# A change to a kernel

A Trainium2 kernel in raw Bass. Each change is traced through the code before it is run; then its result is given, and at the end why.

## The inputs

From the reference program:

~~~python
D_MODEL = 1024
BATCH = 1
SEQ = 512
DEPTH = 1
D_G = D_MODEL // 4
N_GROUPS = 5
D_MIX = N_GROUPS * D_G
N_SUB = 4
HEAD_DIM = D_G // N_SUB
CONV_A = 3
CONV_D = 31
CHUNK = 128
POOL_WINDOWS = (2, 4, 8, 16)
MEM_LEN = 256
LN_EPS = 1e-5
DEEPNORM_ALPHA = (2.0 * DEPTH) ** 0.25
DEEPNORM_BETA = (8.0 * DEPTH) ** -0.25
SPLIT_SIZES = (D_G, D_G, D_G, D_G, D_G, D_G, D_G, D_G, D_G, D_MIX)
D_IN = sum(SPLIT_SIZES)
SPLIT_OFFSETS = tuple(int(o) for o in np.cumsum(SPLIT_SIZES)[:-1])
DEPTH_2 = 2
N_MIXERS = 2
N_MLSTM = (DEPTH_2 + 1) // 2
N_HGRN = DEPTH_2 // 2
CHUNK_2 = 64
M_HEADS = 8
M_DV = D_MODEL // M_HEADS
M_DQK = M_DV // 2
M_QK = M_HEADS * M_DQK
M_V = M_HEADS * M_DV
M_PROJ = 2 * M_QK + 2 * M_V + 2 * M_HEADS
CONV_K = 4
IGATE_CAP = 15.0
HG_EXPAND = 128
HG_HEADS = D_MODEL // HG_EXPAND
HG_DK = HG_EXPAND
HG_DV = D_MODEL // HG_HEADS
HG_PROJ = 2 * HG_HEADS * HG_DK + 2 * D_MODEL
D_FF = 2816
N_EXPERTS = 8
TOP_K = 2
D_FF_EXPERT = D_FF // 2
EPS = 1e-6
NEG = -1e30
def setup_inputs(seed=0):
    out = dict(first_inputs(seed))
    for name, value in second_inputs(seed + 1).items():
        if name != "x":
            out[name + "_2"] = value
    return out
def setup_inputs(seed=0):
    import zlib
    import numpy as np
    out = dict(_drawn_inputs(seed))
    spreads = {}
    factors = {'mem': 3.363,
     'sg_ln_g': 8.0,
     'sg_ln_b': 8.0,
     'sg_b': 4.582,
     'pool_scale': 3.612,
     'cc_dw_b': 8.0,
     'cc_ln_g': 6.406,
     'cc_ln_b': 6.761,
     'w_kv': 3.581,
     'norm1_w_2': 5.624,
     'norm2_w_2': 3.582,
     'final_norm_w_2': 8.894,
     'm_i_bias_2': 8.0,
     'm_conv_b_2': 55.938,
     'm_norm_w_2': 8.0,
     'h_norm_w_2': 8.0}
    for name, (base, spread) in spreads.items():
        noise = np.random.default_rng([zlib.crc32(name.encode()), seed]).standard_normal(out[name].shape)
        drawn = base * np.exp(spread * noise) if base else spread * noise
        out[name] = __import__('jax').numpy.asarray(drawn.astype(out[name].dtype))
    for name, factor in factors.items():
        out[name] = (out[name] * factor).astype(out[name].dtype)
    return out
~~~

## The kernel

This version passes the check below. Parts that the changes do not touch are left out, as marked.

~~~python
import itertools
from contextlib import ExitStack
import concourse.bass as bass
from concourse import mybir
F32 = mybir.dt.float32
U32 = mybir.dt.uint32
ALU = mybir.AluOpType
ACT = mybir.ActivationFunctionType
AX = mybir.AxisListType.X
P = 128
S = 512
ST = S // P
# ... lines 13 to 26 left out
BANKS = 4
# ... lines 28 to 45 left out
def columns(table):
    at, out = 0, {}
    for name, n in table:
        out[name] = (at, at + n)
        at += n
    return out, at
# ... lines 52 to 55 left out
        self.sem, self.n = sem, 0
# ... lines 57 to 65 left out
        self.uses, self.last, self.done = [0] * SLOTS, [0] * SLOTS, 0
    def place(self, n, kt, dram, order=None, base=0):
        plan = Plan()
        plan.order = order or list(range(n))
        plan.n, plan.kt, plan.dram, plan.base = n, kt, dram, base
        plan.done = self.done
        plan.uses = list(self.uses)
        plan.free = list(self.last)
# ... lines 74 to 86 left out
class Chip:
    def __init__(self, nc, ctx):
# ... lines 89 to 101 left out
        self.ones = sb("ones", [P, P])
# ... lines 103 to 130 left out
        self.ps = ctx.enter_context(nc.psum_tensor("banks", [P, 8, S], F32))
        self.loaded = [self.sem(f"slot{s}_loaded") for s in range(SLOTS)]
        self.blocks_done = self.sem("blocks_done")
        self.evac = self.sem("blocks_out")
        self.vlink, self.alink, self.glink = (Link(self.sem(n)) for n in ("dve_step", "act_step", "pool_step"))
# ... lines 136 to 157 left out
def load_first(m, sp, plan, last=SLOTS, first=0):
# ... lines 159 to 165 left out
    w = plan.kt * P
    def load(b, s):
        sp.wait_ge(m.blocks_done, b + (plan.done + 1 - SLOTS))
        sp.dma_start(m.ring[:, s, 0:w], plan.dram[b]).then_inc(m.loaded[s], 16)
    if plan.order != list(range(plan.n)):
        for b in range(SLOTS, plan.n):
            sp.wait_ge(m.blocks_done, b + (plan.done + 1 - SLOTS))
            s = plan.slot(b)
            sp.dma_start(m.ring[:, s, 0:w], plan.dram[plan.order[b]]).then_inc(m.loaded[s], 16)
        return
    turns = plan.n // SLOTS
    if turns > 1:
        with sp.Fori(1, turns) as i:
            for s in range(SLOTS):
                load(i * SLOTS + s, s)
    for b in range(max(turns, 1) * SLOTS, plan.n):
        load(b, b % SLOTS)
def product(m, pe, plan, block, loop=True, after=None, first=None):
    def one(b, s, use, block=block):
        pe.wait_ge(m.loaded[s], use * 16 + 16 * (plan.uses[s] + 1))
        out = b + (plan.done + 1 - BANKS)
        if not isinstance(out, int) or out > 0:
            pe.wait_ge(m.evac, out)
        block(m.ps[:, s % BANKS, :], m.ring[:, s, :]).then_inc(m.blocks_done, 1)
    turns = plan.n // SLOTS if loop else 0
    if turns and first:
        one(0, 0, 0, first)
        for b in range(1, SLOTS):
            one(b, b, 0)
    if turns > bool(first):
        with pe.Fori(int(bool(first)), turns) as i:
            for s in range(SLOTS):
                one(i * SLOTS + s, s, i)
    for b in range(turns * SLOTS, plan.n):
        one(b, b % SLOTS, b // SLOTS)
        if after:
            after(b)
def in_strips(m, out, weights, act, start, stop, skip=False):
    columns = weights.shape[1]
    for at in range(0, columns, m.strip):
# ... lines 206 to 211 stand in the diff
            if ready:
                ready(k)
            last = in_strips(m, bank[:, 0:act.shape[2]], w[:, rows(k, P)], act[:, k, :], k == 0, k == kt - 1)
        return last
    return block
def by_tokens(m, act, kt, tiles):
    def block(bank, w):
        for t in range(tiles):
            for k in range(kt):
                last = m.nc.tensor.matmul(bank[:, rows(t, P)], act[:, k, rows(t, P)], w[:, rows(k, P)],
                                          start=(k == 0), stop=(k == kt - 1))
        return last
    return block
HALF, HK = S // 2, KD // 2
LO, HI = slice(0, HALF), slice(HALF, S)
P1, P7, P6, P2, P5, P4, P3 = range(1, 8)
T1, T3, T2, T4 = range(1, 5)
S3, S1, S2, S4 = range(1, 5)
C11, C22, C21 = range(1, 4)
def multiply(m, out, n, lhs, rhs, onto=False):
    for k in range(n):
        last = in_strips(m, out, lhs(k), rhs(k), k == 0 and not onto, k == n - 1, onto)
    return last
def multiply_tokens(m, out, n, weights, act, onto=False):
    for t in range(2):
        for k in range(n):
            last = in_strips(m, out[:, rows(t, P)], act(k)[:, rows(t, P)], weights(k),
                             t == 0 and k == 0 and not onto, k == n - 1, onto or t > 0)
    return last
def combine_inputs(m, eng, engine, act, sums, base, only=None):
    a11, a12, a21, a22 = act[:, 0:HK, LO], act[:, HK:, LO], act[:, 0:HK, HI], act[:, HK:, HI]
    s1, s2, s3, s4 = sums
    made = lambda a, b, out, op, n: give(eng, engine.tensor_tensor(out, a, b, op), m.inputs, base + n)
    if only in (None, S3):
        made(a11, a21, s3, ALU.subtract, S3)
    if only in (None, S1):
        made(a21, a22, s1, ALU.add, S1)
    if only in (None, S2):
        made(s1, a11, s2, ALU.subtract, S2)
    if only in (None, S4):
        made(a12, s2, s4, ALU.subtract, S4)
class Pairs:
    def __init__(self, m, plan, first, n, act, sums, banks, by_pool, tokens=(), sets=None):
        self.m, self.plan, self.first, self.n, self.act, self.sums, self.banks = m, plan, first, n, act, sums, banks
# ... lines 256 to 294 left out
    def multiply(self, pe, n=1):
        for _ in range(n):
# ... lines 297 to 399 left out
        engine = m.nc.gpsimd if self.by_pool else m.nc.vector
# ... lines 401 to 420 left out
class Norm:
    def __init__(self, m, v, ones, sq, std, eps, centred, waits=True, bank=4):
# ... lines 423 to 426 left out
        self.v, self.ones, self.sq, self.std, self.eps, self.bank = v, ones, sq, std, eps, bank
# ... lines 428 to 434 left out
    def mean(self, m, pe):
        bank, nt = m.ps[:, self.bank, :], self.n
        for i in range(nt):
            last = m.nc.tensor.matmul(bank, self.ones, self.v[:, i, :], start=(i == 0), stop=(i == nt - 1))
        last.then_inc(m.norm_mean, 1)
    def var(self, m, pe):
        nt = self.n
        pe.wait_ge(m.norm_sq, self.k)
        bank = m.ps[:, self.bank + 1, :]
        for i in range(nt):
            last = in_strips(m, bank, self.ones, self.sq[:, i, :], i == 0, i == nt - 1)
# ... lines 446 to 484 left out
        self.bank = 6
# ... lines 486 to 498 left out
        for n, (part, sem, count) in enumerate(parts):
# ... lines 500 to 519 left out
    def scale_tiles(self, m, dve):
        dve.wait_ge(m.rms_spread, self.spread_n)
        for k in range(KD):
            m.nc.vector.scalar_tensor_tensor(m.HN[:, k, :], m.X[:, k, :], self.scale(k), m.ps[:, 7, :], ALU.mult,
                                             ALU.mult).then_inc(m.rms_half, 1)
    def shift_tiles(self, m, act):
        for k in range(KD):
            act.wait_ge(m.rms_half, self.scaled + k + 1)
            m.nc.scalar.activation(m.HN[:, k, :], m.HN[:, k, :], ACT.Identity,
                                   bias=self.shift(k)).then_inc(m.hn_ready, 1)
    def need(self, m, pe):
        return lambda k: pe.wait_ge(m.hn_ready, self.scaled + k + 1)
def give(eng, ins, sem, count, by=1):
    ins.then_inc(sem, by)
    eng.wait_ge(sem, count)
DA, DGT, XC, XA, BA, CA, V, U, Q, GATE = 0, 2, 4, 6, 8, 10, 12, 14, 16, 18
YA, YB, YC, YD, YE = 0, 2, 4, 6, 8
OUT_BEGUN, OUT_REST = (2, 3, 4), (5, 6, 7, 8, 9, 0, 1)
GATES = [GATE + j for j in (YB, YB + 1, YC, YC + 1, YD, YD + 1, YE, YE + 1, YA, YA + 1)]
IN_BLOCKS = [DA, DA + 1, DGT, DGT + 1, Q, Q + 1, V, V + 1, U, U + 1, XC, XC + 1, XA, XA + 1, BA, BA + 1, CA,
             CA + 1] + GATES
IN_HOST = [DA, DA + 1, DGT, DGT + 1, XC, XC + 1, XA, XA + 1, BA, BA + 1, CA, CA + 1, V, V + 1, U, U + 1, Q, Q + 1]
N_SMALL, N_LATER = 12 * 16, 2 * 16
GROUPS, FIRST_GROUPS, EARLY_GROUPS, FIRST_CHUNKS, FFN_CHUNKS = 12 * D // COND, 3, 5, 4, 3
def weigh(m, step, src, out, k):
    w = m.cond[:, k:k + 1]
    if k == 0:
        step(m.nc.vector.tensor_scalar(out, src, w, None, ALU.mult))
    else:
        step(m.nc.vector.scalar_tensor_tensor(out, src, w, out, ALU.mult, ALU.add))
def finish_conditioning(m, step, first, last, sums, scales):
    nc = m.nc
    step(nc.vector.tensor_tensor(m.mod[:, 8 * first:8 * last], sums, m.p("ada_b")[:, 8 * first:8 * last], ALU.add))
    for layer, half, w in scales:
        to = layer * 48 + half * 24 + 8
        step(nc.vector.tensor_scalar(m.mod[:, to:to + 8], m.mod[:, to:to + 8], 1.0, None, ALU.add))
        step(nc.vector.tensor_tensor(m.mod[:, to:to + 8], m.mod[:, to:to + 8], m.p(w, layer * 8, 8), ALU.mult))
def spread_group(m, sums, bank, c):
    for j in range(COND // P):
        for q in range(4):
# ... lines 560 to 565 stand in the diff
    wide = lambda t: t.rearrange("p a c -> p (a c)")
    early_chunk = [wide(t) for t in (A[:, 20:22, :], A[:, 22:24, :], W[:, 14:16, :], W[:, 16:18, :])]
    late_chunk = [wide(t) for t in (A[:, Q:Q + 2, :], A[:, XC:XC + 2, :], W[:, 14:16, :], W[:, 16:18, :])]
    chunk = lambda n: (early_chunk if n < KD else late_chunk)[n % FIRST_CHUNKS]
    sums = m.first_sums = wide(m.spare[:])
    kT, vm = A[:, 28, :].rearrange("p (j c) -> p j c", c=MEM), A[:, 29, :].rearrange("p (t c) -> p t c", c=DG)
    conv, pooled, pool_tmp = W[:, 10:12, :], W[:, 12:14, :], A[:, 18:20, :]
    h_in, v, u = A[:, DA:DA + 2, :], A[:, V:V + 2, :], A[:, U:U + 2, :]
    vT = A[:, 30:32, :].rearrange("p a (b c) -> p (a b) c", c=DG)
    by_mem = lambda t: t.rearrange("p a (b c) -> p (a b) c", c=MEM)
    prob = by_mem(A[:, 24:26, :]), by_mem(A[:, 22:24, :])
    prT = A[:, 26:28, :], A[:, 20:22, :]
    y = lambda j: W[:, j:j + 2, :]
    at = {name: b for b, name in enumerate(IN_BLOCKS)}
    out_of = lambda name: inn.done + at[name] + 1
    names = [IN_BLOCKS[2 * j:2 * j + 2] for j in range(inn.n // 2)]
    halves = lambda t: t.rearrange("p a (b c) -> p (a b) c", c=HALF)
    late_sets = lambda j: tuple(A[:, 28 + i, :].rearrange("p (k c) -> p k c", c=P) for i in range(4))
    last_pairs = len(names) - 2
    pairs = Pairs(m, inn, 0, len(names), m.X, [halves(m.HN[:, 2 * i:2 * i + 2, :]) for i in range(4)],
                  lambda j: tuple(ps[:, bank, 0:HALF] for bank in ((0, 1, 7), (7, 1, 0))[j % 2]), True)
    early = pairs.sets
    pairs.sets = lambda j: early(j) if j < last_pairs else (late_sets(j)[0], late_sets(j)[1:])
    tiles = lambda j: tuple(A[:, name, :] for name in names[j])
    norm_v = Norm(m, v, m.ones256[:], A[:, 2:4, :], A[:, 29, :], m.c("eps5"), True, waits=False, bank=2)
    norm_c = Norm(m, conv, m.ones256[:], A[:, 2:4, :], A[:, 28, :], m.c("eps5"), True, waits=False, bank=4)
    stat = lambda h, i: m.small[:, 16 * (h % 2) + 4 * i:16 * (h % 2) + 4 * i + 4]
    mx, nmx, rs, ri = ((lambda h, i=i: stat(h, i)) for i in range(4))
    m.memT = W[:, 14:18, :].rearrange("p a (b c) -> p (a b) c", c=MEM)
    m.s_mem, m.s_mem_rest, m.s_x, m.s_par, m.s_small, m.s_cond = (m.sem(n) for n in (
        "mem_loaded", "mem_rest_loaded", "x_loaded", "par_loaded", "small_loaded", "cond_ready"))
    chunk_in = m.chunk_in = [m.sem(f"cond_loaded{i}") for i in range(CHUNKS)]
    gated = m.sem("first_gated")
    m.chunk_used, m.acc_ready, m.acc_done = (m.sem("cond_" + n) for n in ("used", "summed", "out"))
    (made, multiplied, vt_out, conv_act, score, score_top, probs, probs_scaled, pt_ready, pt_out, pv_done, pv_out,
     masked) = (m.sem("first_" + n) for n in (
         "vector_results", "single_products", "v_turned_out", "conv_silu", "scores", "score_max", "exp", "probs",
         "probs_turned", "probs_turned_out", "attended", "attended_out", "masked"))
    CONV_SUMMED, V_NORMED, POOL_IN, GATING_USED, CONV_NORMED = range(1, 6)
    V_TURNED, GATING, POOLED, POINTWISE = range(1, 5)
    with nc.Block() as block:
        @block.sync
        def _(sp):
# ... lines 609 to 639 left out
                load_chunk(n)
            for b in range(SLOTS, inn.n):
                load(b)
                if b >= inn.n - SLOTS:
                    load_chunk(KD + b - (inn.n - SLOTS))
            for n in range(2 * KD, FIRST_GROUPS * KD):
                load_chunk(n)
            sp.wait_ge(m.blocks_done, inn.done + 2 * last_pairs)
            load_first(m, sp, out)
        @block.gpsimd
        def _(pool):
            step = m.glink.on(pool)
            for lo, j in ((0, 64), (64, 0)):
                step(nc.gpsimd.memset(m.plw[lo:lo + 64, :, j:j + 64], 0.0))
            for r in range(EXPERTS):
                step(nc.gpsimd.memset(m.rank_caps[:, r:r + 1], float(CAPS[r])))
                step(nc.gpsimd.memset(m.rank_first[:, r:r + 1], float(FIRST[r])))
                step(nc.gpsimd.memset(m.rank_at[:, r:r + 1], float(RANK_AT[r] - EXPERTS)))
            step(nc.gpsimd.memset(m.gates_w[:], 0.0))
            def tables():
                pool.wait_ge(m.s_small, N_SMALL)
                for h in range(4):
                    last = nc.gpsimd.tensor_tensor(m.sgw[:, h, :], m.sgw[:, h, :], m.c("tri"), ALU.mult)
                    give(pool, last, masked, h + 1)
                for j in range(2):
                    step(nc.gpsimd.tensor_copy(m.gates_w[:, :, 32 * j:32 * j + HEADS], m.gw[:, :, rows(j, HEADS)]))
            for which in (T1, T3, T2, T4):
                pairs.combine(pool, 0, which)
            for j in range(pairs.n):
                more = j + 1 < pairs.n
                if more:
                    pairs.combine(pool, j + 1, T1)
                    pairs.combine(pool, j + 1, T3)
                    pairs.combine(pool, j + 1, T2)
                pairs.add(pool, j, C11, tiles(j))
                if more:
                    pairs.combine(pool, j + 1, T4)
                pairs.add(pool, j, C22, tiles(j))
                pairs.add(pool, j, C21, tiles(j))
                if j == 1:
# ... lines 680 to 685 stand in the diff
                    pe.wait_ge(m.s_mem_rest, 16)
            keys, values = by_features(m, m.memT, KD), by_tokens(m, m.memT, KD, 2)
            turn = iter((by_features(m, m.memT, KD, mem_need), keys, values, values))
            product(m, pe, kv, lambda bank, w: next(turn)(bank, w))
            pe.wait_ge(m.s_x, 16)
            def scores(j):
                pe.wait_ge(m.evac, out_of(Q + 1))
                if j:
                    pe.wait_ge(pt_out, 2 * j)
                for t in range(ST):
                    for i in range(2):
                        lo = 64 * i
                        last = nc.tensor.matmul(ps[:, 2 + 2 * i + t // 2, rows(t % 2, MEM)],
                                                A[lo:lo + 64, Q + j, rows(t, P)], kT[lo:lo + 64, j, :], start=True,
                                                stop=True)
                last.then_inc(score, 1)
            def turn_probs(j):
                if j == 0:
                    pe.wait_ge(m.s_small, N_SMALL)
                for i in range(2):
                    pe.wait_ge(probs_scaled, 2 * j + i + 1)
                    for k in range(2):
                        for t in range(ST):
                            last = nc.tensor.transpose(ps[:, 2 + 2 * i + k, rows(t, P)], prob[i][:, t, rows(k, P)],
                                                       m.c("ident"))
                    last.then_inc(pt_ready, 1)
            def attend(j):
                pe.wait_ge(pt_out, 2 * j + 2)
                if j:
                    pe.wait_ge(pv_out, j)
                for k in range(2):
                    for i in range(2):
                        lo = 64 * i
                        last = nc.tensor.matmul(ps[lo:lo + 64, 6, :], vm[:, k, rows(2 * j + i, 64)], prT[i][:, k, :],
                                                start=(k == 0), stop=(k == 1))
                last.then_inc(pv_done, 1)
            def turn_values():
                pe.wait_ge(made, V_NORMED)
                pe.wait_ge(m.norm_std, norm_c.k)
                for c in range(ST):
# ... lines 726 to 797 left out
        def _(act):
# ... lines 799 to 916 left out
        def _(dve):
            step = m.vlink.on(dve)
# ... lines 919 to 954 left out
            for table, value in ((m.ones128, 1 / P), (m.ones256, 1 / DG), (m.ones1024, 1 / D), (m.ones, 1.0)):
# ... lines 956 to 1046 left out
def stage_out(m, a):
    nc, X, W, A, ps = m.nc, m.X, m.W, m.A, m.ps
    plan, m_in = m.plans["out"], m.plans["m_in"]
# ... lines 1050 to 1073 left out
    with nc.Block() as block:
        @block.sync
        def _(sp):
# ... lines 1077 to 1089 left out
        def _(pool):
# ... lines 1091 to 1100 left out
            pool.wait_ge(squared, 1)
            pool.sem_inc(added, 1)
            for i in range(1, KD - 1):
                pool.wait_ge(squared, i + 1)
                nc.gpsimd.tensor_tensor(sq_sum, sq_sum, sq[:, i % 2, :], ALU.add)
                give(pool, nc.gpsimd.tensor_tensor(gsq_sum, gsq_sum, gsq[:, i % 2, :], ALU.add), added, i + 1)
            pool.wait_ge(m.s_zero, 16 * (1 + PASSES))
        @block.tensor
        def _(pe):
            heads = W[:, 0:10, :]
            def piece(b, first, last):
                if first == 0 and b >= BANKS:
                    pe.wait_ge(m.evac, plan.done + b - BANKS + 1)
                out_piece(m, pe, plan, heads, b, range(first, last), 10)
            def stat_col(t, c, n=1):
                return ps[:, 5, 8 * t + c:8 * t + c + n]
            for k in OUT_REST:
                last = nc.tensor.matmul(ps[:, 0, :], m.ring[:, 0, rows(k, P)], heads[:, k, :], start=False,
                                        stop=(k == OUT_REST[-1]), skip_group_check=True)
            last.then_inc(m.blocks_done, 1)
            piece(1, 0, 9)
            pe.wait_ge(m.evac, plan.done + 1)
            nc.tensor.matmul(ps[:, 6, 0:3], m.ones1024[:], part, start=True, stop=True)
            piece(1, 9, 10)
            piece(2, 0, 5)
            pe.wait_ge(summed, 1)
            nc.tensor.matmul(mean, m.ones256[:], total, start=True, stop=True)
            piece(2, 5, 10)
            def spread_early(c):
                pe.wait_ge(m.acc_ready, c + 1)
                spread_group(m, sums[c - FIRST_GROUPS], 7, c).then_inc(m.acc_done, 1)
            piece(3, 0, 10)
            piece(4, 0, 5)
            spread_early(FIRST_GROUPS)
            piece(4, 5, 10)
            piece(5, 0, 10)
            piece(6, 0, 10)
            piece(KD - 1, 0, 3)
            spread_early(FIRST_GROUPS + 1)
            piece(KD - 1, 3, 5)
# ... lines 1141 to 1146 stand in the diff
                for t in range(ST):
                    nc.tensor.matmul(stat_col(t, c), acc[:, rows(t, P)], m.ones1024[:, 0:1], start=(c == 0 and t == 0),
                                     stop=False)
            pe.wait_ge(m.evac, plan.done + KD)
            for t in range(ST):
                nc.tensor.matmul(stat_col(t, 0, 3), X[:, KD - 1, rows(t, P)], last_cols, start=False, stop=False)
            pe.wait_ge(squared, KD)
            for t in range(ST):
                last = nc.tensor.matmul(stat_col(t, 3, 2), sq[:, (KD - 1) % 2, rows(t, P)], last_cols[:, 0:2],
                                        start=False, stop=(t == ST - 1))
            last.then_inc(stat, 1)
            def spread(bank, values):
                for t in range(ST):
# ... lines 1160 to 1165 stand in the diff
            pe.wait_ge(inverse, 2)
            spread(7, power).then_inc(m.rms_spread, 1)
        @block.vector
        def _(dve):
            step = m.vlink.on(dve)
            def conditioning(n):
                c, k = divmod(n, KD)
                dve.wait_ge(chunk_in[n % CHUNKS], 16 * (loaded_before + n // CHUNKS + 1))
                weigh(m, step, chunk[n % CHUNKS], sums[c], k)
                dve.sem_inc(m.chunk_used, 1)
                if k == KD - 1:
                    dve.sem_inc(m.acc_ready, 1)
            def accumulate(i):
                k = order[i]
                x = X[:, k, :]
                if i == 0:
                    step(nc.vector.tensor_scalar(xg_sum, x, g2[:, k:k + 1], None, ALU.mult))
                    step(nc.vector.tensor_scalar(xgb_sum, x, gb[:, k:k + 1], None, ALU.mult))
                    return
                step(nc.vector.tensor_tensor(x_sum, X[:, order[0], :] if i == 1 else x_sum, x, ALU.add))
                step(nc.vector.scalar_tensor_tensor(xg_sum, x, g2[:, k:k + 1], xg_sum, ALU.mult, ALU.add))
                last = nc.vector.scalar_tensor_tensor(xgb_sum, x, gb[:, k:k + 1], xgb_sum, ALU.mult, ALU.add)
                if i < KD - 2:
                    step(last)
                else:
                    give(dve, last, centred, 3)
            ln_g, ln_b = m.p("ln_g"), m.p("ln_b")
            step(nc.vector.tensor_tensor(g2, ln_g, ln_g, ALU.mult))
            step(nc.vector.tensor_tensor(gb, ln_g, ln_b, ALU.mult))
            step(nc.vector.tensor_tensor(b2, ln_b, ln_b, ALU.mult))
            step(nc.vector.tensor_scalar(minus_g, ln_g, -1.0, None, ALU.mult))
            step(nc.vector.memset(last_cols[:, 0:1], 1.0 / D))
            step(nc.vector.tensor_scalar(last_cols[:, 1:2], g2[:, KD - 1:KD], 1.0 / D, None, ALU.mult))
            step(nc.vector.tensor_scalar(last_cols[:, 2:3], gb[:, KD - 1:KD], 1.0 / D, None, ALU.mult))
            step(nc.vector.tensor_reduce(part, cols[:, 0:3 * KD].rearrange("p (v k) -> p v k", k=KD), AX, ALU.add))
            for n in range(begin):
                conditioning(n)
            for b in range(KD):
                x, bank = X[:, b, :], ps[:, b % BANKS, :]
                if b > 2:
# ... lines 1206 to 1249 left out
        def _(act):
# ... lines 1251 to 1274 left out
def ln_tile(m, dve, k):
    step, x = m.vlink.on(dve), m.X[:, k, :]
# ... lines 1277 to 1290 left out
M_BLOCKS = M_FIRST + [block for pair in M_PAIRS for block in pair]
# ... lines 1292 to 1295 left out
def out_piece(m, pe, plan, act_in, b, ks, kt=KD):
# ... lines 1297 to 1299 left out
    for k in ks:
        last = in_strips(m, m.ps[:, b % BANKS, :], m.ring[:, s, rows(k, P)], act_in[:, k, :], k == 0, k == kt - 1)
    if ks[-1] == kt - 1:
        last.then_inc(m.blocks_done, 1)
def add_to_residual(m, dve, plan, gate):
    for b in range(plan.n):
        dve.wait_ge(m.blocks_done, plan.done + b + 1)
        m.nc.vector.scalar_tensor_tensor(m.X[:, b, :], m.ps[:, b % BANKS, :], gate(b), m.X[:, b, :], ALU.mult,
# ... lines 1308 to 1310 left out
class Unnormed:
    def __init__(self, m, name, plan, norm, done, bank, at, bias_bank=5):
        self.plan, self.norm, self.done, self.bank, self.bias_bank = plan, norm, done, bank, bias_bank
        self.steps = m.sem(name + "_steps")
        self.w = m.ring[:, plan.slot(0), 0:D]
        self.bias = m.small[:, at:at + 1]
# ... lines 1317 to 1340 left out
def stage_m(m):
    nc, A, W, ps = m.nc, m.A, m.W, m.ps
    plan, out = m.plans["m_in"], m.plans["m_out"]
    norm_in, norm_out = m.norm_after["out"], m.norm_after["m_out"]
    unnormed = m.unnormed = Unnormed(m, "ffn_first", m.plans["ffn_up"], norm_out,
                                     lambda k: m.plans["m_out"].done + max(k, BANKS) + 1, 0, 62)
    at = {name: b for b, name in enumerate(M_BLOCKS)}
    out_of = lambda kind, h: plan.done + at[kind, h] + 1
# ... lines 1349 to 1363 left out
    tile_of = {"q": lambda h: raw(2 * h), "k": lambda h: raw(2 * h + 1), "v": lambda h: values[:, h, :], "o": o_tile}
    tiles = lambda j: tuple(tile_of[kind](h) for kind, h in M_PAIRS[j])
    begun = lambda h: M_AHEAD + sum(M_BESIDE[:h])
    beside = lambda h: [divmod(n, 7) for n in range(begun(h), begun(h + 1))]
    convolved = {h: M_PAIRS[3 * h // 2] for h in (0, 2, 4)}
    scores = (ps[:, 2, :], ps[:, 3, P:], ps[:, 4, 2 * P:], ps[:, 4, 0:P])
    gates, gate_in, gate_soft, floor_log, floor_out, conv_in, conv_out, c_ready, cT_ready, cT_out, row_out, \
        rows_stored, keys_added, edge, decay, score, prob_ready, counted, summed, head_out = (m.sem("m_" + n) for n in (
            "gates", "gate_rows", "gate_funcs", "floor_log", "floor_exp", "conv_in", "conv_out", "decay_row",
            "decay_turned", "decay_taken", "max_row", "rows_stored", "keys_added", "edge", "decay", "scores",
            "weights", "weight_sums", "values", "head_out"))
    max_in, floor_in = ([m.sem(f"m_{n}_in{i}") for i in range(2)] for n in ("max_rows", "floor_rows"))
    norms = [Norm(m, values[:, h:h + 1, :], m.ones128[:], W[:, 5:6, :], W[:, 10, :], m.c("eps6"), False, bank=6)
             for h in range(HEADS)]
    EARLY = 6
    with nc.Block() as block:
        @block.sync
        def _(sp):
            load_rest(m, sp, plan)
            load_first(m, sp, out)
            load_rest(m, sp, out)
            load_first(m, sp, m.plans["ffn_up"], SLOTS, SLOTS // 2)
            load_first(m, sp, m.plans["ffn_up"], SLOTS // 2)
        @block.tensor
        def _(pe):
            go = lambda n: pairs.multiply(pe, n)
            def totals(h):
                pe.wait_ge(prob_ready, h + 1)
                pe.wait_ge(m.evac, out_of("v", h))
                if h:
                    pe.wait_ge(m.norm_in, norms[h - 1].in_k)
                    pe.wait_ge(m.norm_std, norms[h - 1].k)
                else:
                    pe.wait_ge(cT_out, 1)
                for i in range(ST):
                    last = nc.tensor.matmul(ps[:, 7, i * P:], values[:, h, rows(i, P)], probs[h % 2][:, i, i * P:],
                                            start=(i == 0), stop=(i == ST - 1))
                last.then_inc(summed, 1)
                pe.wait_ge(keys_added, (ST - 1) * (h + 1))
                nc.tensor.matmul(ps[:, 6, 0:P], m.ones[:], probs[h % 2][:, 0, 0:P], start=True, stop=True)
# ... lines 1404 to 1409 stand in the diff
                last = nc.tensor.matmul(ps[0:32 + HEADS, 4, :], m.gates_w[:, k, :], m.HN[:, k, :], start=(k == 0),
                                        stop=(k == KD - 1))
                if k == KD - 1:
                    last.then_inc(gates, 1)
                last = nc.tensor.matmul(ps[:, 0, :], m.ring[:, 0, rows(k, P)], m.HN[:, k, :], start=(k == 0),
                                        stop=(k == KD - 1))
            last.then_inc(m.blocks_done, 1)
            pe.wait_ge(m.loaded[1], 16 * (plan.uses[1] + 1))
            by_features(m, m.HN, KD)(ps[:, 1, :], m.ring[:, 1, :]).then_inc(m.blocks_done, 1)
            go(7)
            pe.wait_ge(c_ready, 1)
            for t in range(ST):
                last = nc.tensor.transpose(ps[:, 6, rows(t, HEADS)], g["i"][:, rows(t, P)],
                                           m.c("ident")[0:HEADS, 0:HEADS])
            last.then_inc(cT_ready, 1)
            go(M_AHEAD - 7)
            for h in range(HEADS):
                lo = 64 * (h % 2)
                if h:
                    pe.wait_ge(prob_ready, h)
                pe.wait_ge(conv_out, 2 * (h // 2 + 1))
                for i in range(ST):
                    last = nc.tensor.matmul(scores[i], qk_tile("k", h // 2)[lo:lo + 64, rows(i, P)],
                                            qk_tile("q", h // 2)[lo:lo + 64, i * P:], start=True, stop=True)
                last.then_inc(score, 1)
                if h >= 2:
                    norms[h - 2].pe(m, pe)
                ahead = min(M_TOTALS, M_BESIDE[h])
                go(ahead)
                if h:
                    totals(h - 1)
                go(M_BESIDE[h] - ahead)
                if h == HEADS - 1:
# ... lines 1443 to 1449 stand in the diff
            out_piece(m, pe, out, values, 2, range(0, EARLY))
            norms[HEADS - 1].pe(m, pe)
            out_piece(m, pe, out, values, 3, range(0, EARLY))
            for b in range(4):
                for k in range(EARLY, HEADS):
                    pe.wait_ge(head_out, k + 1)
                    out_piece(m, pe, out, values, b, (k,))
            for b in range(4, out.n):
                pe.wait_ge(m.evac, out.done + b - BANKS + 1)
                if b == out.n - 2:
                    out_piece(m, pe, out, values, b, range(0, KD // 2))
                    unnormed.bias_of(m, pe)
                    out_piece(m, pe, out, values, b, range(KD // 2, KD))
                else:
                    out_piece(m, pe, out, values, b, range(KD))
            unnormed.product(m, pe, 0, 2)
            norm_out.stat_of_sums(m, pe)
            unnormed.product(m, pe, 2, UNNORMED)
            norm_out.spread(m, pe)
        @block.scalar
        def _(act):
            step = m.alink.on(act)
            def take(kind, h):
                act.wait_ge(m.blocks_done, out_of(kind, h))
                nc.scalar.activation(raw(convs.index((kind, h))), ps[:, at[kind, h], :], ACT.Copy).then_inc(m.evac, 1)
            def take_pair(j):
                kind, h = M_PAIRS[j][0]
                how = ACT.Sigmoid if kind == "o" else ACT.Copy
                a, b = tiles(j)
                act.wait_ge(m.added, pairs.added_no(j, C21))
                act.wait_ge(m.blocks_done, pairs.blocks_no(j))
                last = nc.scalar.activation(b[:, LO], pairs.banks(j)[0], how)
                if kind == "o":
                    step(last)
                    step(nc.scalar.activation(b[:, HI], b[:, HI], how))
                    last = nc.scalar.activation(a, a, how)
                last.then_inc(m.evac, 2)
            def keep(j, i):
                kind, h = M_PAIRS[j][0]
                if i + 1 == P2 and kind == "o" and h >= 4:
# ... lines 1490 to 1563 left out
        def _(pool):
# ... lines 1565 to 1621 left out
        def _(dve):
            step = m.vlink.on(dve)
# ... lines 1624 to 1715 left out
def stage_ffn(m):
    nc, A, W, X, HN, ps = m.nc, m.A, m.W, m.X, m.HN, m.ps
# ... lines 1718 to 1754 left out
    bank = lambda j, i: ps[:, 3 * (j % 2) + i, 0:HALF]
    with nc.Block() as block:
        @block.sync
        def _(sp):
# ... lines 1759 to 1779 left out
        def _(pe):
# ... lines 1781 to 1850 left out
        def _(act):
# ... lines 1852 to 1892 left out
        def _(pool):
# ... lines 1894 to 1928 left out
        def _(dve):
            step = m.vlink.on(dve)
# ... lines 1931 to 2005 left out
            for i in range(outs):
# ... lines 2007 to 2020 left out
                if i == 0:
                    at = 48 + 24
                    wide = lambda t: t.unsqueeze(2).broadcast_to([P, KD, EXPERTS])
                    step(nc.vector.tensor_tensor(m.rw_shifted[:], m.rw[:], wide(m.mod[:, at:at + 8]), ALU.mult))
                    step(nc.vector.tensor_tensor(m.rw_scaled[:], m.rw[:], wide(m.mod[:, at + 8:at + 16]), ALU.mult))
                    one = m.ones[:, 0:1].broadcast_to([P, CAP])
# ... lines 2027 to 2038 left out
H_BLOCKS = H_FIRST + [block for pair in H_PAIRS for block in pair] + list(H_LAST.values())
# ... lines 2040 to 2044 left out
def stage_h(m):
    m.strip = 64
    nc, A, W, ps = m.nc, m.A, m.W, m.ps
    plan, out = m.plans["h_in"], m.plans["h_out"]
    norm, norm_out = m.norm_after["ffn_down"], m.norm_after["h_out"]
    at = {name: b for b, name in enumerate(H_BLOCKS)}
    out_of = lambda kind, h: plan.done + at[kind, h] + 1
# ... lines 2052 to 2087 left out
    with nc.Block() as block:
        @block.sync
        def _(sp):
# ... lines 2091 to 2094 left out
        def _(pe):
            by_feature = by_features(m, m.HN, KD)
            def project(kind, h):
                b = at[kind, h]
# ... lines 2099 to 2173 left out
            for b in range(4, out.n):
                pe.wait_ge(m.evac, out.done + b - BANKS + 1)
# ... lines 2176 to 2182 left out
            for k in range(KD):
                last = in_strips(m, ps[:, 4, 0:EXPERTS], m.ones[:], m.rw_shifted[:, k, :], k == 0, k == KD - 1)
# ... lines 2185 to 2192 left out
        def _(act):
            step = m.alink.on(act)
            def take(kind, h):
                act.wait_ge(m.blocks_done, out_of(kind, h))
                bank = ps[:, at[kind, h] % 2, :]
# ... lines 2198 to 2323 left out
        def _(pool):
# ... lines 2325 to 2360 left out
        def _(dve):
            step = m.vlink.on(dve)
# ... lines 2363 to 2468 left out
def stage_moe(m, a):
    nc, A, W, ps = m.nc, m.A, m.W, m.ps
# ... lines 2471 to 2476 left out
    logits, l2, eq, one1, one2, both, place = (tok(i) for i in range(7))
# ... lines 2478 to 2484 left out
    top1, top2, at, slot1, slot2 = (col(i) for i in range(5))
# ... lines 2486 to 2495 left out
    done = m.stream.done
# ... lines 2497 to 2530 left out
    after = KD * ROWS + KE * CAP
    again = m.norm_after["late"]
    final.scale = again.scale = lambda k: m.p("final", k)
    final.bank = again.bank = 4
# ... lines 2535 to 2574 left out
    with nc.Block() as block:
        @block.gpsimd
        def _(pool):
# ... lines 2578 to 2612 left out
            def gather(table, at):
                for t in range(ST):
                    for j in range(2):
                        c = at + j * ST + t
                        nc.gpsimd.indirect_dma_start(
                            got[2 * t + j], None, table, bass.IndirectOffsetOnAxis(ap=m.table[:, c:c + 1], axis=0)
                        ).then_inc(got_sem[2 * t + j], 16)
            def late():
                pool.wait_ge(turned, PASSES * GATHERS - 1)
                for i in range(2):
                    pool.wait_ge(y_stored[i], PASSES * stored[i] - unstored[i])
                pool.sem_inc(order, 1)
                gather(m.d_result, late_at)
            passes(pool, body, between=[(added, 2 * KD + 1)], late=late)
        @block.sync
        def _(sp):
            sp.wait_ge(ids, 1)
            def body(p):
                with sp.Fori(0, EXPERTS) as r:
                    e = sp.value_load(m.table[0:1, bass.ds(r + (over_at + 1), 1)], min_val=0, max_val=EXPERTS - 1)
                    for b in range(total):
                        s = b % SLOTS
                        prev = b - SLOTS if b >= SLOTS else (used[s] - 1) * SLOTS + s - total
                        sp.wait_ge(m.blocks_done, p * per_pass + r * total + (done + prev + 1))
                        src = a["w_moe_up"][e * up + b] if b < up else a["w_moe_down"][e * down + (b - up)]
                        w = D if b < up else FFE
                        sp.dma_start(m.ring[:, s, 0:w], src).then_inc(m.loaded[s], 16)
            def store(norm):
                for k in range(KD):
                    sp.wait_ge(m.rms_half, norm.scaled + k + 1)
                    sp.dma_start(a["out"][:, k, :], m.HN[:, k, :]).then_inc(m.stored, 16)
            def late():
                store(again)
                sp.wait_ge(m.stored, 2 * 16 * KD)
            passes(sp, body, lambda: store(final), [(m.stored, 16 * KD)], late)
            sp.wait_ge(m.stored, 16 * KD)
        @block.tensor
        def _(pe):
            def turn_rows(t):
                if t >= 2:
                    pe.wait_ge(row_out, t - 1)
                for k in range(KD):
                    last = nc.tensor.transpose(ps[:, 2 * (t % 2) + k // 4, rows(k % 4, P)], m.X[:, k, rows(t, P)],
                                               m.c("ident"))
# ... lines 2657 to 2662 stand in the diff
                last = nc.tensor.matmul(ps[:, 5, (ST + 1 - n) * EXPERTS:(ST + 1) * EXPERTS], m.ones[:], both_of(n),
                                        start=False, stop=(n == 1))
            last.then_inc(placed, 1)
            turn_rows(2)
            turn_rows(3)
            def gather_first(k, t):
                last = nc.tensor.matmul(ps[:, x0_banks[k % len(x0_banks)], 0:CAP], x_rows[:, t, rows(k, P)],
# ... lines 2670 to 2675 stand in the diff
                for k in range(x0_first):
                    gather_first(k, t)
            for k in range(x0_first, KD):
                if k >= len(x0_banks):
                    pe.wait_ge(x0_out, k - len(x0_banks) + 1)
                for t in range(ST):
                    gather_first(k, t)
            def body(p):
                def turn(i):
                    pe.wait_ge(got_sem[i % BUFS], p * (16 * got_used[i % BUFS]) + 16 * (
                        i // BUFS + (i % BUFS > 0) + (not first_pass(p))))
                    if not first_pass(p) or i >= 3:
                        pe.wait_ge(turned_out, p * GATHERS + (i - 2))
                    for k in range(KD):
                        last = nc.tensor.transpose(ps[:, 4 + 2 * (i % 2) + k // 4, rows(k % 4, P)],
                                                   got[i % BUFS][:, rows(k, P)], m.c("ident"))
                    last.then_inc(turned, 1)
                def turn_result(r):
                    pe.wait_ge(m.evac, p * per_pass + (r * total + done + total))
                    pe.wait_ge(turned_out, p * GATHERS + (need[min(r + 1, EXPERTS - 1)] - 1))
                    for k in range(KD):
                        last = nc.tensor.transpose(ps[:, 4 + k // 4, rows(k % 4, P)], yT[:, k, 0:P], m.c("ident"))
                    width = tail_at[r] + CAPS[r] - P
                    for k in range(KD if closes_group(r) else 0):
                        last = nc.tensor.transpose(ps[0:width, 6 + k // 4, rows(k % 4, P)], tails[:, k, 0:width],
                                                   m.c("ident"))
                    last.then_inc(y_turned, 1)
                if not first_pass(p):
                    pe.wait_ge(y_copied, p * copies)
                    pe.sem_inc(order, 1)
                    for i in range(need[0]):
                        turn(i)
                for r in range(EXPERTS):
                    base, cap = r * total + done, CAPS[r]
                    m.strip = 64 if cap < P else P
                    if not (first_pass(p) and r == 0):
                        pe.wait_ge(turned_out, p * GATHERS + (need[r] - 1))
                    pe.sem_inc(order, 1)
                    closing = first_pass(p) and r == last_rank
                    if closing:
                        turn_slots()
                    for b in range(total):
# ... lines 2718 to 2731 left out
                        prev = b - BANKS if b >= BANKS else max(range(b, total, BANKS)) - total
                        pe.wait_ge(m.evac, p * per_pass + (base + prev + 1))
                        kt = KD if b < up else KE
                        for k in range(kt):
# ... lines 2736 to 2741 left out
                            out = ps[:, b % BANKS, 0:cap]
                            if b >= up and r >= turned_ranks:
                                w, act, out = act, w, ps[0:cap, b % BANKS, 0:P]
# ... lines 2745 to 2799 left out
        def _(act):
# ... lines 2801 to 2812 left out
            def body(p):
# ... lines 2814 to 2837 left out
                def result_rows(at, n):
                    return m.d_first[at:at + n, :] if first_pass(p) else m.d_result[bass.ds((p - 1) * ROWS + at, n), :]
# ... lines 2840 to 2846 left out
                for r in range(EXPERTS):
                    base, cap = r * total + done, CAPS[r]
                    closing = first_pass(p) and r == last_rank
                    for j in range(KE):
# ... lines 2851 to 2857 left out
                        nc.scalar.activation(silu_t[j % 2][:, 0:cap], ps[:, 2 * j % BANKS, 0:cap],
# ... lines 2859 to 2863 left out
                    for d in range(down - closing):
# ... lines 2865 to 2868 left out
                        if r < turned_ranks:
                            to = yT[:, d, 0:P]
                            nc.scalar.activation(tails[:, d, tail_at[r]:tail_at[r] + cap - P], ps[:, b % BANKS, P:cap],
# ... lines 2872 to 2876 left out
                        nc.scalar.activation(to, ps[0:min(cap, P), b % BANKS, 0:P], ACT.Copy).then_inc(m.evac, 1)
# ... lines 2878 to 2915 left out
        def _(dve):
            step = m.vlink.on(dve)
            def best(l, top, one):
# ... lines 2919 to 2921 left out
                step(nc.vector.tensor_reduce(at, eq, AX, ALU.min))
                step(nc.vector.tensor_tensor(one, over("iota"), wide(at), ALU.is_equal))
# ... lines 2924 to 3031 left out
            def body(p):
                for r in range(EXPERTS):
                    base, cap = r * total + done, CAPS[r]
                    closing = first_pass(p) and r == last_rank
                    for j in range(KE):
                        dve.wait_ge(silu, p * (KE * EXPERTS) + (r * KE + j + 1))
                        dve.wait_ge(m.blocks_done, p * per_pass + (base + 2 * j + 2))
                        nc.vector.tensor_tensor(hid[:, j, 0:cap], silu_t[j % 2][:, 0:cap],
                                                ps[:, (2 * j + 1) % BANKS, 0:cap], ALU.mult).then_inc(m.evac, 2)
                        if closing and 4 <= j < 4 + ST:
                            mix(j - 4, 1)
                    if closing:
# ... lines 3044 to 3048 left out
                        nc.vector.tensor_copy(rows_of(r)[:, rows(KD - 1, P)],
                                              ps[:, (total - 1) % BANKS, 0:P]).then_inc(m.evac, 1)
# ... lines 3051 to 3080 left out
def lay_out(np, i):
# ... lines 3082 to 3091 left out
    out["par"] = np.concatenate([by_tile(np, vectors[n]) if n in vectors else
                                 row(i["m_i_bias_2"] if n == "mi_b" else i["m_f_bias_2"]) for n, _ in PARAMS], 1)
    s, t = np.arange(P)[:, None], np.arange(P)[None, :]
    win = np.array([[2, 4], [8, 16]])[:, :, None].repeat(64, 2).reshape(2, P).T
    consts = {"ident": s == t, "tri": s <= t, "neg": np.where(s > t, -BIG, 0.0),
# ... lines 3097 to 3099 left out
              "iota": np.broadcast_to(np.arange(EXPERTS) - EXPERTS, (P, EXPERTS)), "one": np.ones((P, 1)),
              "before": s < t, "first_row": np.broadcast_to(np.arange(EXPERTS) * CAP, (P, EXPERTS)),
              "tok_id": s + P * np.arange(ST)[None, :]}
    out["cst"] = np.concatenate([consts[n].astype(np.float32) for n, _ in CONSTS], 1)
# ... lines 3104 to 3143 left out
~~~

## The check

Each version is built for the chip and then run in the instruction-level simulator with its race detector on. The run must end, and the outputs must be finite and agree with the reference within bounds. A version can fail by a data race, a semaphore race, a deadlock, NaN or inf, wrong values, a read of memory that it has not written, or a refusal by the build. The simulator fills memory that was never written with NaN and refuses most reads of bytes that still belong to an earlier tile.

## Change 1, to the kernel above

~~~diff
--- before.py
+++ after.py
@@ -206,6 +206,9 @@
         part = slice(at, min(at + m.strip, columns))
         last = m.nc.tensor.matmul(out[part], weights[:, part], act, start=start, stop=stop, skip_group_check=skip)
     return last
+def keep_busy(m, bank, n, at=0):
+    for _ in range(n):
+        m.nc.tensor.matmul(m.ps[:, bank, at:at + P], m.ones[:], m.ones[:], start=True, stop=True)
 def by_features(m, act, kt, ready=None):
     def block(bank, w):
         for k in range(kt):
@@ -560,6 +563,7 @@
             last = m.nc.tensor.matmul(m.ps[rows(q, 32), bank, c * 8 + j:c * 8 + j + 1], sums[:, rows(4 * j + q, 32)],
                                       m.ones[:, 0:1], start=True, stop=True)
     return last
+ONES_MADE = 4
 def stage_first(m, a):
     nc, A, W, ps = m.nc, m.A, m.W, m.ps
     kv, inn, out = m.plans["kv"], m.plans["in"], m.plans["out"]
@@ -680,6 +684,8 @@
                     tables()
         @block.tensor
         def _(pe):
+            pe.wait_ge(m.vlink.sem, ONES_MADE)
+            keep_busy(m, 0, 12)
             pe.wait_ge(m.s_mem, 16)
             def mem_need(k):
                 if k == KD // 2:
@@ -1141,6 +1147,8 @@
             for c, acc in enumerate((x_sum, xg_sum, xgb_sum, sq_sum, gsq_sum)):
                 piece(KD - 1, 5 + c, 6 + c)
                 if c == 0:
+                    pe.wait_ge(m.evac, plan.done + BANKS + 1)
+                    keep_busy(m, 0, 5)
                     pe.wait_ge(centred, 3)
                 if c == 3:
                     pe.wait_ge(added, KD - 1)
@@ -1160,6 +1168,7 @@
                     last = nc.tensor.transpose(ps[:, bank, rows(t, P)], values[:, t:t + 1].broadcast_to([P, P]),
                                                m.c("ident"))
                 return last
+            keep_busy(m, 0, 8)
             pe.wait_ge(inverse, 1)
             spread(2, inv)
             spread(3, shifted).then_inc(m.ln_rows, 1)
@@ -1404,6 +1413,7 @@
                 nc.tensor.matmul(ps[:, 6, P:], m.ones[:], key_sum[:, h % 2, :], start=True,
                                  stop=True).then_inc(counted, 1)
             need = norm_in.need(m, pe)
+            keep_busy(m, 0, 12)
             pe.wait_ge(m.loaded[0], 16 * (plan.uses[0] + 1))
             for k in range(KD):
                 need(k)
@@ -1443,7 +1453,9 @@
                     pe.wait_ge(head_out, EARLY)
                     pe.wait_ge(m.evac, plan.done + plan.n)
                     out_piece(m, pe, out, values, 0, range(0, EARLY))
+            keep_busy(m, 1, 5)
             norms[HEADS - 2].pe(m, pe)
+            keep_busy(m, 1, 8)
             totals(HEADS - 1)
             pe.wait_ge(m.evac, plan.done + plan.n)
             out_piece(m, pe, out, values, 1, range(0, EARLY))
@@ -2657,6 +2669,7 @@
                 last.then_inc(row_ready, 1)
             turn_rows(0)
             turn_rows(1)
+            keep_busy(m, 5, 5, 2 * P)
             pe.wait_ge(chosen, 1)
             nc.tensor.matmul(ps[:, 5, 0:(ST + 1) * EXPERTS], m.c("before"), both_of(ST + 1), start=True, stop=False)
             for n in range(ST, 0, -1):
@@ -2670,6 +2683,7 @@
                                         chosen_slot[:, t, :], start=(t == 0), stop=(t == ST - 1))
                 if t == ST - 1:
                     last.then_inc(x0_made, 1)
+            keep_busy(m, 5, 4, 2 * P)
             for t in range(ST):
                 pe.wait_ge(first_slots, t + 1)
                 pe.wait_ge(row_out, t + 1)
~~~

### Trace

1. The hunks, in order.
- H1: new `keep_busy(m, bank, n, at=0)`: n matmuls `ones.T @ ones` into `ps[:, bank, at:at + P]`, `start=True, stop=True`, no semaphore increment.
- H2: constant `ONES_MADE = 4`.
- H3: `stage_first`, PE: `pe.wait_ge(m.vlink.sem, ONES_MADE)`, then 12 fillers into bank 0, columns 0:128.
- H4: `stage_out`, PE, at `c == 0`: wait `m.evac >= plan.done + BANKS + 1`, then 5 fillers into bank 0.
- H5: `stage_out`, PE: 8 fillers into bank 0 before `wait_ge(inverse, 1)`.
- H6: `stage_m`, PE: 12 fillers into bank 0 at the start of the block.
- H7: `stage_m`, PE: 5 fillers into bank 1 before `norms[HEADS - 2].pe`, 8 more before `totals(HEADS - 1)`.
- H8: `stage_moe`, PE: 5 fillers into bank 5, columns 256:384, before `wait_ge(chosen, 1)`.
- H9: `stage_moe`, PE: 4 fillers into the same place before the `gather_first` loops.

2. H1, legality. The output is [128, 128] fp32, 512 bytes per partition, inside one 2 KiB bank for `at` = 0 and for `at` = 256 (columns 256:384 of 512). `m.ones = sb("ones", [P, P])` is in SBUF and serves as both operands; `totals` already uses `m.ones[:]` as the stationary operand, and `spread_group` uses `m.ones[:, 0:1]` as the moving one. Each filler opens and closes its own group. By the Trainium skill, "PSUM — Partial Sum Buffer", a `first_mm` matmul clears the written-bits of the whole bank on the quadrants it writes, here all four, and leaves other data in place. So each site raises two questions: is a group open in that bank, and can another engine still touch the bank.

3. H2 and H3, the read of `m.ones`. The DVE block begins `step = m.vlink.on(dve)` and later runs `for table, value in ((m.ones128, ...), (m.ones256, ...), (m.ones1024, ...), (m.ones, 1.0)):`. The table has four entries and `m.ones` is the fourth, which agrees with `ONES_MADE = 4` when these are the first four steps on `vlink`. Lines 919 to 954 and the loop body are left out, so the count of earlier steps cannot be formed. The printed lines show a wait on the right semaphore with a matching count. Bank 0 has no earlier user in this first stage. The first `kv` block, `one(0, 0, 0)`, writes `ps[:, 0, 0:256]` with `k == 0` as start, on the same engine after the fillers. The Trainium skill, "TensorE: Matmul & The Clock Gate", states that matmuls start and end in program order, so the real result overwrites the filler.

4. H4. Blocks use bank `b % 4`: b = 0 and b = 4 use bank 0, b = 7 uses bank 3. Does the filler hit block 4's result before it is read? Block b is evacuated when `evac` reaches `plan.done + b + 1`, as `piece` shows: for b = 4 it waits `plan.done + 4 - 4 + 1`, the evacuation of block 0. The new wait is `plan.done + 5`, the evacuation of block 4, the last user of bank 0. Can it be met? `piece(4, 5, 10)` incremented `blocks_done` earlier in the PE program. `piece(KD - 1, 0, 3)` already waited for `plan.done + 4`, and the passing code later waits for `plan.done + KD`. The DVE lines between evacuations 3 and 4 are partly left out; the printed ones wait on `chunk_in`, and the PE has already issued both `spread_early` calls. No printed wait depends on what follows the filler. The open group at this point is block 7 in bank 3, and the `stat_col` group starts afterwards in bank 5; bank 0 carries neither.

5. H5. By now PE has passed `wait_ge(m.evac, plan.done + KD)`, so all eight blocks are out of banks 0 to 3. The statistics DVE reads sit in bank 5; the following `spread` calls write banks 2, 3 and 7. Bank 0 holds nothing live in the printed lines, and the filler's neighbours on PE write other banks.

6. H6. The fillers are the first PE work of the `stage_m` block. The next write to bank 0 is `matmul(ps[:, 0, :], m.ring[:, 0, rows(k, P)], m.HN[:, k, :], start=(k == 0), ...)`, which at k = 0 has no `evac` wait: its guards are `loaded[0]` and `need(0)`. The last reader of bank 0 was the evacuation of block 4 in `stage_out`, ordered before PE by the `plan.done + KD` wait of step 5. The norm readers running at the start use banks 2, 3 and 7. At k = 0 the real matmul restarts the bank over all 512 columns.

7. H7. Bank 1 belongs to the pair products or projections of `m_in`; their bank map is left out. Is bank 1 free? The lines just before the hunk are `pe.wait_ge(head_out, EARLY)`, `pe.wait_ge(m.evac, plan.done + plan.n)`, `out_piece(m, pe, out, values, 0, range(0, EARLY))`, under `if h == HEADS - 1:`, the last trip, h = 7. That wait covers every evacuation of the plan, and it is the same count that guards the real write `out_piece(..., 1, range(0, EARLY))` after `totals`. Both filler runs therefore fall after the wait and before block 1's group opens with k = 0. The open group is block 0 in bank 0, k = 0 to 5, continued at k = 6, 7; the fillers clear bank 1's bits only. Scores use banks 2 to 4, `totals` 6 and 7, norms 7. Bank 1 is idle in this window.

8. H8. `turn_rows(0)` writes banks 0, 1 and `turn_rows(1)` banks 2, 3. The filler writes bank 5 before `wait_ge(chosen, 1)`. Could DVE read router logits from bank 5 before `chosen`? The printed router line in `stage_h` writes `ps[:, 4, 0:EXPERTS]`; the remaining router lines and DVE's first reads are left out. No printed line reads bank 5 here. The placement group starts afterwards with `start=True` on columns 0:40.

9. H9. The placement result in `ps[:, 5, 0:40]` is signalled by `placed`. The filler writes columns 256:384 with no wait between `last.then_inc(placed, 1)` and itself other than those of `turn_rows(2)` and `turn_rows(3)`: `row_out >= 1` and `row_out >= 2`. The first wait that follows the placement read, `pe.wait_ge(first_slots, t + 1)`, comes after the filler. The bytes are disjoint, so the data survives; only bits are cleared, and the group is closed at `stop=(n == 1)`. The Trainium skill, "PSUM — Partial Sum Buffer", warns that a PE write and another engine's read of one bank and quadrant collide even on disjoint columns. The filler covers all four quadrants. The reader of `placed` (DVE, lines 2924 to 3031) and the incrementer of `row_out` are left out. A `row_out >= 2` wait orders the filler after that reader only if the row copies are ordered after it; no printed line shows this. The printed lines give a PE write to bank 5 directly after the signal that releases a reader of bank 5, with nothing tying the two.

10. Weighing. H3 to H7 each close on a printed wait: `ONES_MADE`, `plan.done + BANKS + 1`, `plan.done + KD`, `plan.done + plan.n`. H8 has no printed reader. H9 stays open: the result in bank 5 must be read by another engine between `placed` and `first_slots`, and the four fillers land in that same interval with waits on `row_out` alone. No NaN, wrong value or deadlock follows from any step. The forecast is a PSUM bank conflict at H9, with a pass as the alternative should `row_out` happen to order the read.

Verdict before the run: it fails with a data race (chance of passing: 45 in 100).

### Result

The version failed with a data race.

~~~text
PsumBankConflict: PSUM bank conflict (core 0): DVE READ(banks) and the earlier PE WRITE(banks) both use PSUM bank 5, partitions 0-31, and nothing orders them: the earlier instruction is PE instruction #4687 and engine DVE is only synchronized with PE instructions through #4669.
Prior Instruction I-13787 :  PE Matmult out=[dt.float32@banks_set+2816:[[4096, 128], [1, 128]]] in=[dt.float32@sb_ones_set:[[128, 128], [1, 128]], dt.float32@sb_ones_set:[[128, 128], [1, 128]]] start_tensor_calc=True stop_tensor_calc=True tile_size=(128, 128) tile_position=(0, 0) 
Current Instruction I-23174 : DVE TensorScalarPtr wait:S[r_ranks]>=1 out=[dt.float32@sb_work_set+1600:[[9216, 128], [1, 8]]] in=[dt.float32@banks_set+2592:[[4096, 128], [1, 8]], 8, dt.float32@sb_cst_set+932:[[1081, 128], [1, 8]]] op0=AluOpType.mult reverse0=False op1=AluOpType.subtract reverse1=False apply_transpose=False is_tensor_scalar_addr=False is_scalar_tensor_tensor=True is_tensor_tensor_scan=False negate_second_output=False  update:S[dve_step]++1
~~~

## Trying a fix

Step 9 found this fault. Offset 2816 is 5 * 512 + 256, a filler's columns; the DVE read at 2592 is the placement's 32:40. Likely #4669 is the last placement matmul; sixteen transposes later, #4687 is an H9 filler. A repair needs a bank without that reader.

~~~diff
--- before.py
+++ after.py
@@ -2684,5 +2684,5 @@
                 if t == ST - 1:
                     last.then_inc(x0_made, 1)
-            keep_busy(m, 5, 4, 2 * P)
+            keep_busy(m, 4, 4, 2 * P)
             for t in range(ST):
                 pe.wait_ge(first_slots, t + 1)
~~~

Bank 5 then gets no PE write between placed and the gathers' waits. In stage_moe the tensor block writes bank 4 nowhere before the gathers, and the router values left there by stage_h likely feed the choice that chosen signals, already awaited. The fillers stay in the idle interval, and no count changes. The risk is a left-out reader of bank 4 after chosen, or a later fault; a pass is likelier. Chance of passing: 77 in 100.

The patched version passed the check.

The run confirms that the check accepts bank 4 for the four fillers; it was not run on a chip. This cures the conflict by separating the banks, adds no wait and gives up no filler. "A repair needs a bank without that reader" is too strong: a wait covering all of that reader's reads of bank 5, not the reported one alone, would also do. That bank 4's readers finish before `chosen` is a guess at left-out lines, as is the placing of #4669.

## Why change 1 failed

The rule that decides the case comes from the Trainium skill, "PSUM — Partial Sum Buffer": two engines that access one bank and quadrant at the same time collide, even on disjoint columns. On a chip an overlap raises `PSUM_COLLISION` and can give the reader wrong data. Before the change these lines were protected because, after `placed`, PE ran only `turn_rows(2)` and `turn_rows(3)`, in banks 0 to 3, before waiting on `first_slots`. Whether that wait covers the DVE read, and which banks the gathers then write, stands in left-out lines.

The trace in hindsight. Step 9 decided it. The reader's lines are left out; the message now shows the read itself. The doubt whether `row_out >= 2` orders that read before the filler is settled: it does not. Steps 3, 4, 7 and 8 also leaned on left-out lines. Step 10 says that H3 closes on `ONES_MADE`, which is more than step 3 had shown: it could not count the earlier steps on `vlink`. The patched version keeps fillers at those sites, and the check accepts them together; chip behaviour there is not run.

To carry over. When a matmul is added, even a dummy one, check that something orders it against every read or write by another engine in the same PSUM bank and the 32-partition quadrants it writes; choosing unused columns of a live bank does not avoid the collision.
